# A change to a kernel

A Trainium2 kernel in raw Bass. Each change is traced through the code before it is run; then its result is given, and at the end why.

## The inputs

From the reference program:

~~~python
D_MODEL = 1024
BATCH = 1
SEQ = 256
DEPTH = 2
DEC_BATCH = 8
DEC_SEQ = 4
PAST_LEN = 2048
PAGE_SIZE = 128
CHUNK = 128
N_GROUPS_A = 8
D_A = 1024
GROUP_A = D_A // N_GROUPS_A
D_B = 1024
CONV_W = 3
D_PLE = 256
N_KEYS = 128
N_EXPERTS = N_KEYS * N_KEYS
PEER_HEADS = 8
D_QUERY = 256
D_HALF = D_QUERY // 2
TOPK = 16
PEER_BLOCK = 256
EPS = 1e-6
D_IN = 2 * D_A + 3 * D_B + 2 * D_MODEL
kernel_name = 'hybrid_gmlp_shortconv_peer_decoder_step'
_drawn_inputs = setup_inputs
def setup_inputs(seed: int = 0) -> dict:
    key = jax.random.key(seed)
    ks = jax.random.split(key, 32)
    f32 = jnp.float32
    nrm = lambda k, s, sc: (jax.random.normal(k, s, f32) * sc).astype(f32)
    gain = lambda k, s: 1.0 + 0.02 * jax.random.normal(k, s, f32)
    return {
        'x_prompt': nrm(ks[0], (BATCH, SEQ, D_MODEL), 1.0),
        'x_sample': nrm(ks[1], (DEC_BATCH, DEC_SEQ, D_MODEL), 1.0),
        'state_conv': nrm(ks[2], (DEPTH, DEC_BATCH, CONV_W - 1, D_B), 1.0),
        'p_prompt': nrm(ks[3], (DEPTH, BATCH, SEQ, D_PLE), 1.0),
        'p_sample': nrm(ks[4], (DEPTH, DEC_BATCH, DEC_SEQ, D_PLE), 1.0),
        'ln1': gain(ks[5], (DEPTH, D_MODEL)),
        'w_in': nrm(ks[6], (DEPTH, D_MODEL, D_IN), D_MODEL ** -0.5),
        'ln_v': gain(ks[7], (DEPTH, D_A)),
        'w_s': nrm(ks[8], (DEPTH, N_GROUPS_A, CHUNK, CHUNK), CHUNK ** -0.5),
        'b_s': gain(ks[9], (DEPTH, N_GROUPS_A, CHUNK)),
        'conv_w': nrm(ks[10], (DEPTH, CONV_W, D_B), CONV_W ** -0.5),
        'w_a': nrm(ks[11], (DEPTH, D_A, D_MODEL), D_A ** -0.5),
        'w_b': nrm(ks[12], (DEPTH, D_B, D_MODEL), D_B ** -0.5),
        'w_o': nrm(ks[13], (DEPTH, D_MODEL, D_MODEL), D_MODEL ** -0.5),
        'ln2': gain(ks[14], (DEPTH, D_MODEL)),
        'w_q': nrm(ks[15], (DEPTH, D_MODEL, PEER_HEADS * D_QUERY), D_MODEL ** -0.5),
        'k1': nrm(ks[16], (DEPTH, N_KEYS, D_HALF), D_HALF ** -0.5),
        'k2': nrm(ks[17], (DEPTH, N_KEYS, D_HALF), D_HALF ** -0.5),
        'u_tab': nrm(ks[18], (DEPTH, N_EXPERTS, D_MODEL), D_MODEL ** -0.5),
        'v_tab': nrm(ks[19], (DEPTH, N_EXPERTS, D_MODEL), PEER_HEADS ** -0.5),
        'ln3': gain(ks[20], (DEPTH, D_MODEL)),
        'w_pg': nrm(ks[21], (DEPTH, D_MODEL, D_MODEL), D_MODEL ** -0.5),
        'w_ple': nrm(ks[22], (DEPTH, D_PLE, D_MODEL), D_PLE ** -0.5),
        'ln_f': gain(ks[23], (D_MODEL,)),
    }
def setup_inputs(seed=0):
    import zlib
    import numpy as np
    out = dict(_drawn_inputs(seed))
    spreads = {}
    factors = {'ln3': 19.532, 'ln_f': 8.435}
    for name, (base, spread) in spreads.items():
        noise = np.random.default_rng([zlib.crc32(name.encode()), seed]).standard_normal(out[name].shape)
        drawn = base * np.exp(spread * noise) if base else spread * noise
        out[name] = __import__('jax').numpy.asarray(drawn.astype(out[name].dtype))
    for name, factor in factors.items():
        out[name] = (out[name] * factor).astype(out[name].dtype)
    return out
~~~

## The kernel

This version passes the check below. Parts that the changes do not touch are left out, as marked.

~~~python
import concourse.bass as bass
from concourse import mybir
from contextlib import ExitStack
P = 128
DEPTH = 2
D = 1024
C = D // P
SEQ, DEC_B, DEC_S = 256, 8, 4
DEC = DEC_B * DEC_S
T = SEQ + DEC
CHUNK = 128
GROUPS = 8
HEADS = 8
KEYS = 128
TOPK = 16
D_PLE = 256
CP = D_PLE // P
EPS = 1e-6
TILES = SEQ // P
PER_BLOCK = P // DEC
S_BLOCKS = HEADS // PER_BLOCK
BLOCKS = S_BLOCKS + TILES * HEADS
PAIRS = BLOCKS // 2
PICKS = S_BLOCKS * TOPK
RING = 3
N_EXPERTS = KEYS * KEYS
W_SCALE = 32768.0
W_TINY = 2.0 ** -24
EXT = 2 + SEQ + DEC_B * (2 + DEC_S)
SEGS = ["v", "u", "c", "x", "b", "ga", "gb"]
Q_A = 14
Q_B = 16
Q_O = 18
Q_Q = 20
Q_U = 24
Q_V = Q_U + KEYS // 4
Q_PLE = Q_V + KEYS // 4
Q_PG = Q_PLE + 1
QUADS = Q_PG + 2
UNITS = 4 * QUADS
U_MIX = 16
GROUP = 4
N_GROUPS = SEQ // GROUP
PER_QUAD = N_GROUPS // U_MIX
U_ONLY = 3
U_TOP = KEYS // 4 - U_ONLY - U_MIX
N_FINE = 4 * (U_TOP + U_ONLY)
LOWS = KEYS + 1
E_MIX = 4 * (U_TOP + U_ONLY)
EVACS = UNITS - KEYS - 2 * 4
NORMS = 4
SQUARES = 4 * C
V_BANK = [0, 1, 2, 3, 5, 6, 7, 4]
OUT_BANK = [4, 5, 6, 7, 2, 3, 4, 5]
PLE_BANK = [0, 0, 6, 2]
GATE_BANK = [0, 1, 2, 3, 5, 6, 7, 3]
PREPS = 8 * C + CP
T_OPS = 4 * C
HALF = KEYS // 8
X_UNITS = C * T // SEQ
X_UPS = 2 * C
# ... lines 62 to 65 left out
ALU = mybir.AluOpType
ACT = mybir.ActivationFunctionType
AX = mybir.AxisListType
LOWEST = -3.0e38
def hybrid_trunk(nc, stream, u_rows, x_in, pe_in, conv_in, gains_in, ws_in, ws_blk_in, bias_in, keys_in,
                 y_out, conv_out, v_out):
    ctx = ExitStack()
    with ctx:
        def sb(name, shape, dt, where=ctx):
            return where.enter_context(nc.sbuf_tensor(name, shape, dt))
        def sem(name):
            return ctx.enter_context(nc.semaphore(name))
# ... lines 78 to 81 left out
        h_lo = sb("h_lo", [P, C, T], F32R)
        gains = sb("gains", [P, DEPTH, 8, C], F32)
        iota = sb("iota", [P, P], F32)
        ident = sb("ident", [P, P], F32)
# ... lines 86 to 99 left out
        z = sb("z", [P, 7 * C, T], F32, front)
        t_op = sb("t_op", [P, C, T], F32, front)
        b_hi = sb("b_hi", [P, C, T], F32R, front)
        b_lo = sb("b_lo", [P, C, T], F32R, front)
        ext = sb("ext", [P, C, EXT], F32, front)
        root = sb("root", [P, T], F32, front)
        mixer = ExitStack()
        v_tok = sb("v_tok", [P, 3, D], F32, mixer)
# ... lines 108 to 111 left out
        after = sb("after", [P, C, 2 + 2 * DEC_B], F32, mixer)
# ... lines 113 to 149 left out
        ps = ctx.enter_context(nc.psum_tensor("ps", [P, 8, 512], F32))
# ... lines 151 to 153 left out
        def small(at, n):
            return ps[:, 6, at:at + n]
# ... lines 156 to 160 left out
        x_keep = nc.dram_tensor("x_keep", (P, C * T), F32, kind="Internal").ap()
# ... lines 162 to 176 left out
        mixw_ok = sem("mixw_ok")
        pe_got = sem("pe_got")
        keys_got = sem("keys_got")
        kept = sem("kept")
        back = sem("back")
        out_v = sem("out_v")
        out_c = sem("out_c")
        out_y = sem("out_y")
        sq_ok = sem("sq_ok")
        sum_ok = sem("sum_ok")
        ss_ok = sem("ss_ok")
        rt_ok = sem("rt_ok")
        t_ok = sem("t_ok")
        conv_ok = sem("conv_ok")
        op_hi = sem("op_hi")
        op_lo = sem("op_lo")
        plus = sem("plus")
        scaled = sem("scaled")
        sig = sem("sig")
        tr_ok = sem("tr_ok")
        tok_ok = sem("tok_ok")
        s_ok = sem("s_ok")
        s_used = sem("s_used")
        s_sum = sem("s_sum")
        part_hi = sem("part_hi")
        sq_dve = sem("sq_dve")
        sq_last = sem("sq_last")
        x_up = sem("x_up")
        cx_ok = sem("cx_ok")
        after_ok = sem("after_ok")
        tap_ok = [sem(f"tap_ok{k}") for k in range(3)]
        sc_ok = sem("sc_ok")
        sc_in = sem("sc_in")
        top_ok = sem("top_ok")
        ex_ok = sem("ex_ok")
        rt_w = sem("rt_w")
        rT_ok = sem("rT_ok")
        rT_in = sem("rT_in")
        hot_eq = sem("hot_eq")
        hot_up = sem("hot_up")
        hot_low = sem("hot_low")
        g_ok = sem("g_ok")
        g_used = sem("g_used")
        iota_ok = sem("iota_ok")
        au_ok = sem("au_ok")
        ones_ok = sem("ones_ok")
        m_hi = sem("m_hi")
        m_lo = sem("m_lo")
        fold_ok = sem("fold_ok")
        copies_ok = sem("copies_ok")
        xs_ok = sem("xs_ok")
        v_tile = sem("v_tile")
        v_half = sem("v_half")
        v_hi = sem("v_hi")
        v_lo = sem("v_lo")
# ... lines 232 to 236 left out
        ring_used = sem("ring_used")
        dots_ok = sem("dots_ok")
        gelu_s = sem("gelu_s")
        share_ok = sem("share_ok")
        block = ctx.enter_context(nc.Block())
        def flat(ap):
            return ap.rearrange("p a b -> p (a b)")
        def sample(ap):
            return ap.rearrange("p c (b s) -> p c b s", b=DEC_B)
        def unit_ap(tensor, k):
            return tensor[:, bass.ds(k, 1), :].rearrange("p o n -> p (o n)")
        @block.sync
        def _(sp):
            quads = stream.rearrange("(q j) p n -> j q p n", j=4)
            sp.dma_start(gains[:, :, :, :], gains_in).then_inc(gains_got, 16)
            sp.dma_start(raw[:, 0, :], quads[0, 0]).then_inc(raw_in[0], 16)
            for c in range(0, C, 2):
                sp.dma_start(x[:, c:c + 2, :], x_in[:, c:c + 2, :]).then_inc(x_got[c // 2], 16)
            for j in range(1, 4):
                sp.dma_start(raw[:, j, :], quads[j, 0]).then_inc(raw_in[j], 16)
            with sp.Fori(1, DEPTH * QUADS) as q:
                free = [sp.snap(q * 4 + (j - 3)) for j in range(4)]
                for j in range(4):
                    src = quads[j][bass.ds(q, 1)].rearrange("o p n -> (o p) n")
                    sp.wait_ge(lo, free[j])
                    sp.dma_start(raw[:, j, :], src).then_inc(raw_in[j], 16)
            for c in range(0, C, 2):
                sp.wait_ge(t_ok, DEPTH * T_OPS + c + 2)
                sp.dma_start(y_out[:, c:c + 2, :], t_op[:, c:c + 2, :]).then_inc(out_y, 16)
        @block.gpsimd
        def _(pool):
            v_rows = stream.rearrange("k p n -> (k p) n")
            pool.iota(iota[:, :], [[1, P]], base=0, channel_multiplier=0,
                      allow_small_or_imprecise_dtypes=True).then_inc(const_pool, 1)
            pool.wait_ge(const_dve, 3)
            pool.affine_select(ident[:, :], ident[:, :], [[-1, P]], ALU.is_equal, 0.0, base=0,
                               channel_multiplier=1).then_inc(const_pool, 1)
            def sum_chunks(n, direct=0):
                acc = sq[:, 0, :]
                for k in range(1, C - direct):
                    pool.wait_ge(sq_ok, n + k + 1)
                    a = pool.tensor_tensor(acc, acc, sq[:, k, :], ALU.add)
                    if k < C - direct - 1:
                        pool.drain()
                a.then_inc(sum_ok, 1)
            for L in range(DEPTH):
                sum_chunks(L * SQUARES)
                pool.wait_ge(x_up, L * X_UPS + C)
                pool.sem_inc(passed, 1)
                pool.memset(ws_blk[:, :, :], 0.0)
                pool.drain()
                pool.dma_start(ws[:, :, :], ws_in[bass.ds(L, 1)].rearrange("o p g t -> (o p) g t")
                               ).then_inc(mixw_got, 16)
                pool.dma_start(bias[:, :, :], bias_in[bass.ds(L, 1)].rearrange("o p g t -> (o p) g t")).then_inc(mixw_got, 16)
                pool.dma_start(prev[:, :, :, :].rearrange("p c b s -> p (c b s)"),
# ... lines 292 to 306 left out
                sum_chunks(L * SQUARES + C)
                pool.wait_ge(t_ok, L * T_OPS + 2 * C)
                pool.sem_inc(passed, 1)
                pool.dma_start(v_out[bass.ds(L, 1)].rearrange("o p c t -> (o p) c t"),
                               t_op[:, :, SEQ:T]).then_inc(out_v, 16)
                pool.wait_ge(conv_got, L * 32 + 32)
                pool.sem_inc(passed, 1)
# ... lines 314 to 327 left out
                pool.dma_start(conv_out[bass.ds(L, 1)].rearrange("o p c s -> (o p) (c s)"),
                               flat(after[:, :, :])).then_inc(out_c, 16)
                pool.wait_ge(t_ok, L * T_OPS + 3 * C)
                pool.sem_inc(passed, 1)
                pool.dma_start(keys[:, :, :], keys_in[bass.ds(L, 1)].rearrange("o p h k -> (o p) h k")
# ... lines 333 to 340 left out
                def lower(k, lo_col, hi_col):
                    return pool.tensor_tensor(w_lo[:, k % 2, lo_col:hi_col], raw[:, k, lo_col:hi_col],
                                              w_hi[:, k % 2, lo_col:hi_col].bitcast(F32), ALU.subtract)
# ... lines 344 to 349 left out
                def gather(k):
                    table, at = (u_rows, 0) if k < PICKS else (v_rows, 1)
                    if k >= RING:
                        pool.wait_ge(ring_used, L * (2 * PICKS) + (k - RING + 1))
                        pool.sem_inc(passed, 1)
                    pool.indirect_dma_start(ring[k % RING], None, table,
                                            bass.IndirectOffsetOnAxis(ap=rows[:, at, k % PICKS:k % PICKS + 1], axis=0)
                                            ).then_inc(ring_in[k % RING], 16)
                pool.wait_ge(rows_ok, L + 1)
                pool.sem_inc(passed, 1)
                for k in range(RING - 1):
                    gather(k)
                def lower_unit(q, j):
                    pool.wait_ge(hi, L * UNITS + q * 4 + (j + 3))
                    lower((j + 2) % 4, 0, D // 2).then_inc(lo_half, 1)
                    lower((j + 2) % 4, D // 2, D).then_inc(lo, 1)
                with pool.Fori(Q_V - U_MIX, Q_V - 1) as q:
                    for j in range(4):
                        lower_unit(q, j)
                for j in range(3):
                    lower_unit(Q_V - 1, j)
                pool.wait_ge(evac, L * EVACS + (4 + 4 * Q_V))
                pool.sem_inc(passed, 1)
                pool.dma_start(pe_op[:, :, :], pe_in[bass.ds(L, 1)].rearrange("o p c t -> (o p) c t")
                               ).then_inc(pe_got, 16)
                for k in range(RING - 1, 2 * PICKS):
                    gather(k)
                    if k == PICKS:
                        pool.wait_ge(m_lo, L * KEYS + X_UNITS)
                        pool.sem_inc(passed, 1)
                        pool.dma_start(flat(x[:, :, :]), x_keep).then_inc(back, 16)
                pool.drain()
                sum_chunks(L * SQUARES + 3 * C, direct=C // 2)
            pool.wait_ge(out_v, 16 * DEPTH)
            pool.wait_ge(out_c, 16 * DEPTH)
            pool.wait_ge(kept, 16 * DEPTH)
            pool.wait_ge(out_y, 16 * C // 2)
        @block.scalar
        def _(act):
            for _ in range(4):
                act.nop().then_inc(evac, 1)
            act.wait_ge(const_dve, 3)
            def squares(c):
                act.activation(sq[:, c, :], x[:, c, :], ACT.Square).then_inc(sq_ok, 1)
            act.activation(spare[:, :], eps[:, :], ACT.Copy)
            act.wait_ge(raw_in[0], 16)
            act.activation(w_hi[:, 0, :], raw[:, 0, :], ACT.Copy).then_inc(hi, 1)
            act.wait_ge(gains_got, 16)
            for c in range(C):
                act.wait_ge(x_got[c // 2], 16)
                act.activation(h_hi[:, c, :], x[:, c, :], ACT.Copy, scale=gains[:, 0, 0, c:c + 1]).then_inc(op_hi, 1)
            act.wait_ge(raw_in[1], 16)
            act.activation(w_hi[:, 1, :], raw[:, 1, :], ACT.Copy).then_inc(hi, 1)
            for c in range(C):
                squares(c)
            for L in range(DEPTH):
                q0 = L * QUADS
                u0 = L * UNITS
                def split(q, j):
                    act.wait_ge(raw_in[j], (q0 + q) * 16 + 16)
                    act.activation(w_hi[:, j % 2, :], raw[:, j, :], ACT.Copy).then_inc(hi, 1)
                def split_ple(j):
                    act.wait_ge(raw_in[j], (q0 + Q_PLE) * 16 + 16)
                    act.activation(w_hi[:, j % 2, 0:D // 2], raw[:, j, 0:D // 2], ACT.Copy).then_inc(hi, 1)
                def segment(q_first, quads, evacuate):
                    with act.Fori(0, quads) as i:
                        for j in range(4):
                            act.wait_ge(mm, u0 + i * 4 + (4 * q_first + j + 1))
                            evacuate(i, j).then_inc(evac, 1)
                            split(i + (q_first + (j + 2) // 4), (j + 2) % 4)
# ... lines 420 to 435 left out
                def fine_segment(first, quads, beside=None):
                    with act.Fori(first, first + quads) as i:
                        fine_quad(i, beside)
                def bring_table(func):
                    act.activation(spare[:, :], eps[:, :], func)
                def mean_root(n):
                    bring_table(ACT.Sqrt)
                    act.wait_ge(ss_ok, L * NORMS + n)
                    act.activation(root[:, :], ps[:, 4, 0:T], ACT.Sqrt, bias=eps[:, 0:1],
                                   scale=1.0 / D).then_inc(rt_ok, 1)
                def upper(dst, src, scale=1.0):
                    act.activation(dst, src, ACT.Copy, scale=scale).then_inc(op_hi, 1)
                def gain(kind, c):
                    return gains[:, :, :, :].rearrange("p l k c -> p (l k c)")[:, bass.ds(L * (8 * C) + kind * C + c, 1)]
                def emptied(n):
                    act.wait_ge(evac, L * EVACS + (n + 5))
                def to_z(first, func):
                    def evacuate(i, j):
                        return act.activation(unit_ap(z, i * 4 + (first + j)), ps[:, j, 0:T], func)
                    return evacuate
                def step(q, j):
                    act.wait_ge(mm, u0 + q * 4 + (j + 1))
                    split(q + (j + 2) // 4, (j + 2) % 4)
                def gelu(n):
                    emptied(n)
                    return act.activation(unit_ap(z, n), unit_ap(z, n), ACT.Gelu_apprx_tanh)
# ... lines 462 to 470 left out
                with act.Fori(0, 2) as i:
                    for j in range(4):
                        step(i + 2, j)
                        act.wait_ge(t_ok, L * T_OPS + i * 4 + (j + 1))
                        upper(unit_ap(b_hi, i * 4 + j), unit_ap(t_op, i * 4 + j))
                        gelu(i * 4 + (8 + j))
                        act.activation(unit_ap(sq, i * 4 + j), unit_ap(z, i * 4 + j), ACT.Square).then_inc(sq_ok, 1)
# ... lines 478 to 485 left out
                def to_rows(k):
                    act.wait_ge(tr_ok, L * 3 + (k + 1))
                    for half in range(2):
                        rows = P if k < 2 else DEC
                        a = act.activation(v_tok[0:rows, k, half * 512:half * 512 + 512],
                                           ps[0:rows, 4 + (2 * k + half) % 4, :], ACT.Copy)
                    a.then_inc(tok_ok, 1)
# ... lines 493 to 497 left out
                def mixed(c):
                    act.wait_ge(s_used, L * GROUPS + (c + 1))
                    upper(h_hi[:, c, :], z[:, 8 + c, :])
                def first_tap(c):
                    if c == C - 1:
                        act.wait_ge(op_lo, L * PREPS + (2 * C + 1))
                        act.sem_inc(passed, 1)
                    act.wait_ge(cx_ok, L * C + (c + 1))
                    act.activation(conv[:, c, 0:EXT - 2], ext[:, c, 0:EXT - 2], ACT.Copy, scale=taps[:, 0, c:c + 1]
                                   ).then_inc(tap_ok[0], 1)
# ... lines 508 to 529 left out
                with act.Fori(0, 2) as i:
                    for j in range(4):
                        step(i + Q_B, j)
                        act.wait_ge(t_ok, L * T_OPS + i * 4 + (2 * C + j + 1))
                        upper(unit_ap(h_hi, i * 4 + j), unit_ap(t_op, i * 4 + j))
                for c in range(C):
# ... lines 536 to 547 left out
                with act.Fori(0, 2) as i:
                    for j in range(4):
                        step(i + (Q_Q + 1), j)
                        act.wait_ge(t_ok, L * T_OPS + i * 4 + (3 * C + j + 1))
                        upper(unit_ap(h_hi, i * 4 + j), unit_ap(t_op, i * 4 + j))
                for b in range(PER_BLOCK):
# ... lines 554 to 569 left out
                def one_tiles(e, n):
                    return act.activation(mat[:, bass.ds(e, n), :].rearrange("p o t -> p (o t)"),
                                          ones[:, 0:1].to_broadcast([P, n * SEQ]), ACT.Copy)
# ... lines 573 to 581 left out
                def low_halves(g, b, of):
                    act.wait_ge(hot_up, L * N_GROUPS + g + 1)
                    for t in of:
                        act.activation(hots[b][:, 2, t, :], hots[b][:, 0, t, :], ACT.Copy,
                                       scale=routeT[:, 3, bass.ds(g * GROUP + t, 1)]).then_inc(hot_low, 1)
                def mixing_gelu(j):
                    act.activation(ps[:, j, 0:SEQ], ps[:, j, 0:SEQ], ACT.Gelu_apprx_tanh).then_inc(au_ok, 1)
                def mat_upper(e, j):
                    act.activation(h_hi[:, j, 0:SEQ], unit_ap(mat, e), ACT.Copy).then_inc(m_hi, 1)
                def rest_of_ones(u, j):
                    if j == 2:
                        act.wait_ge(rT_in, L + 1)
                        low_halves(0, 0, range(GROUP))
                    one_tiles((u - (E_MIX - 4)) * below + E_MIX, below)
# ... lines 596 to 618 left out
                def expert_quads(first, last):
                    with act.Fori(first, last) as i:
                        for j in range(4):
                            k = (j + 2) % 4
                            act.wait_ge(v_half, L * KEYS + i * 4 + (j + 1))
                            act.wait_ge(raw_in[k], (q0 + i) * 16 + (16 * (Q_V + (j + 2) // 4) + 16))
                            act.activation(w_hi[:, k % 2, 0:D // 2], raw[:, k, 0:D // 2], ACT.Copy).then_inc(v_hi, 1)
                            mat_upper(i * 4 + (j + 3), (j + 3) % 4)
                            act.wait_ge(mm, u0 + i * 4 + (4 * Q_V + j + 1))
                            act.activation(w_hi[:, k % 2, D // 2:D], raw[:, k, D // 2:D], ACT.Copy).then_inc(hi, 1)
# ... lines 629 to 635 left out
                def unit_done(q, j):
                    act.wait_ge(mm, u0 + (q * 4 + j + 1))
                def keep_sum(tile, half):
                    act.activation(v_sum[:, tile, half * 512:half * 512 + 512], ps[:, 4 + 2 * tile + half, :], ACT.Copy,
                                   scale=1.0 / W_SCALE).then_inc(sum_act, 1)
                for j in range(2):
                    act.wait_ge(v_half, L * KEYS + (KEYS - 3 + j))
# ... lines 643 to 657 left out
                def gained(c):
                    act.wait_ge(x_up, L * X_UPS + (C + c + 1))
                    upper(b_hi[:, c, :], x[:, c, :], gain(3, c))
                def keep_ple(j):
                    for k in range(2):
                        a = act.activation(z[:, 2 * j + k, :], ps[:, PLE_BANK[j] + k, 0:T], ACT.Copy)
                    a.then_inc(evac, 1)
                def gate_upper(j):
                    act.wait_ge(raw_in[j], (q0 + Q_PG) * 16 + 16)
                    act.activation(w_hi[:, j, D // 2:D], raw[:, j, D // 2:D], ACT.Copy).then_inc(part_hi, 1)
                def gate_rest(j):
                    unit_done(Q_PLE, j + 2)
                    act.activation(w_hi[:, j, 0:D // 2], raw[:, j, 0:D // 2], ACT.Copy).then_inc(hi, 1)
# ... lines 671 to 691 left out
                def sigmoid(c):
                    act.wait_ge(scaled, L * C + (c + 1))
                    act.activation(ps[:, GATE_BANK[c], 0:T], ps[:, GATE_BANK[c], 0:T], ACT.Sigmoid).then_inc(sig, 1)
                def next_operand(c):
                    act.wait_ge(x_up, L * X_UPS + (2 * C + c + 1))
                    if L < DEPTH - 1:
                        upper(h_hi[:, c, :], x[:, c, :], gain(7, c))
                    squares(c)
                step(Q_PG, 0)
                step(Q_PG, 1)
                mean_root(4)
                step(Q_PG, 2)
                sigmoid(0)
                sigmoid(1)
                next_operand(0)
                step(Q_PG, 3)
                sigmoid(2)
                next_operand(1)
                step(Q_PG + 1, 0)
                sigmoid(3)
                sigmoid(4)
                next_operand(2)
                for c in range(5, C):
                    if c == 5 or L < DEPTH - 1:
                        step(Q_PG + 1, c - 4)
                    sigmoid(c)
                    next_operand(c - 2)
                next_operand(C - 2)
                if L < DEPTH - 1:
                    next_operand(C - 1)
            act.activation(spare[:, :], eps[:, :], ACT.Sqrt)
            act.wait_ge(ss_ok, DEPTH * NORMS + 1)
            act.activation(root[:, :], ps[:, 4, 0:T], ACT.Sqrt, bias=eps[:, 0:1], scale=1.0 / D).then_inc(rt_ok, 1)
        @block.vector
        def _(dve):
            dve.memset(ones[:, :], 1.0).then_inc(const_dve, 1)
            dve.memset(ident[:, :], 1.0).then_inc(const_dve, 1)
            dve.memset(eps[:, :], EPS).then_inc(const_dve, 1)
            for _ in range(2):
                dve.nop().then_inc(g_used, 1)
            dve.wait_ge(gains_got, 16)
            dve.sem_inc(x_up, C)
            def first_lower(j):
                dve.wait_ge(hi, j + 1)
                dve.tensor_tensor(w_lo[:, j, :], raw[:, j, :], w_hi[:, j, :].bitcast(F32),
                                  ALU.subtract).then_inc(lo, 1)
            first_lower(0)
            for c in range(C):
                dve.wait_ge(op_hi, c + 1)
                dve.scalar_tensor_tensor(out=h_lo[:, c, :], in0=x[:, c, :], scalar=gains[:, 0, 0, c:c + 1],
                                         in1=h_hi[:, c, :].bitcast(F32), op0=ALU.mult, op1=ALU.subtract
                                         ).then_inc(op_lo, 1)
            first_lower(1)
            dve.wait_ge(const_pool, 2)
            dve.tensor_tensor(fold[:, :], ident[:, 0:DEC], ident[:, DEC:2 * DEC], ALU.add)
            dve.drain()
            for b in range(2, PER_BLOCK):
                dve.tensor_tensor(fold[:, :], fold[:, :], ident[:, b * DEC:b * DEC + DEC], ALU.add)
                dve.drain()
            dve.memset(row_base[:, 0:1], 0.0)
            dve.memset(row_base[:, 1:2], 4.0 * Q_V * P)
            dve.drain().then_inc(fold_ok, 1)
            for L in range(DEPTH):
                u0 = L * UNITS
                def split(q, j):
                    dve.wait_ge(hi, u0 + q * 4 + (j + 1))
                    dve.tensor_tensor(w_lo[:, j % 2, :], raw[:, j, :], w_hi[:, j % 2, :].bitcast(F32),
                                      ALU.subtract).then_inc(lo, 1)
                def ahead(q, j):
                    split(q + (j + 2) // 4, (j + 2) % 4)
                def segment(q_first, quads):
                    dve.sem_inc(passed, 1)
                    with dve.Fori(0, quads) as i:
                        for j in range(4):
                            ahead(i + q_first, j)
                def gain(kind, c):
                    return gains[:, :, :, :].rearrange("p l k c -> p (l k c)")[:, bass.ds(L * (8 * C) + kind * C + c, 1)]
                def evacuated(quads):
                    dve.wait_ge(evac, L * EVACS + (4 + 4 * quads))
                def inverse_root(n):
                    dve.wait_ge(rt_ok, L * NORMS + n)
                    dve.reciprocal(root[:, :], root[:, :])
                    dve.drain()
                def normalised(kind, c, src):
                    dve.scalar_tensor_tensor(out=unit_ap(t_op, c), in0=unit_ap(src, c), scalar=gain(kind, c),
                                             in1=root[:, :], op0=ALU.mult, op1=ALU.mult).then_inc(t_ok, 1)
                def lower(n, c, hi_of, lo_of, src):
                    dve.wait_ge(op_hi, L * PREPS + n + 1)
                    dve.tensor_tensor(unit_ap(lo_of, c), unit_ap(src, c), unit_ap(hi_of, c).bitcast(F32),
                                      ALU.subtract).then_inc(op_lo, 1)
                def lower_scaled(n, c, kind, hi_of, lo_of):
                    dve.wait_ge(op_hi, L * PREPS + n + 1)
                    dve.scalar_tensor_tensor(out=lo_of[:, c, :], in0=x[:, c, :], scalar=gain(kind, c),
                                             in1=hi_of[:, c, :].bitcast(F32), op0=ALU.mult, op1=ALU.subtract
                                             ).then_inc(op_lo, 1)
                def evacuate(q, j, dst, factor):
                    dve.wait_ge(mm, u0 + q * 4 + (j + 1))
                    dve.tensor_tensor(dst, ps[:, j, 0:T], factor, ALU.mult).then_inc(evac, 1)
                def first_v(n):
                    dve.wait_ge(mm, u0 + (n + 1))
                    dve.tensor_tensor(z[:, n, :], ps[:, V_BANK[n], 0:T], root[:, :], ALU.mult).then_inc(evac, 1)
                for n in range(3):
                    ahead(0, n)
# ... lines 795 to 805 left out
                for i in range(2):
                    for j in range(4):
                        evacuate(i + 2, j, unit_ap(z, i * 4 + (8 + j)), root[:, :])
                        normalised(0, i * 4 + j, x)
                        if i * 4 + j < C - 1:
                            ahead(i + 2, j)
                        lower(i * 4 + (C + j), i * 4 + j, b_hi, b_lo, t_op)
                ahead(3, 3)
                ahead(4, 0)
# ... lines 815 to 822 left out
                def biased(g):
                    dve.wait_ge(s_ok, L * GROUPS + (g + 1))
                    dve.tensor_tensor(ps[:, 4 + g % 4, 0:T], ps[:, 4 + g % 4, 0:T], bias[:, g, :],
                                      ALU.add).then_inc(s_sum, 1)
                def spatial(g):
                    dve.wait_ge(s_sum, L * GROUPS + (g + 1))
                    dve.tensor_tensor(z[:, 8 + g, :], ps[:, 4 + g % 4, 0:T], z[:, 8 + g, :],
                                      ALU.mult).then_inc(s_used, 1)
                def mixed_lower(c):
                    dve.wait_ge(op_hi, L * PREPS + (2 * C + c + 1))
                    dve.tensor_tensor(h_lo[:, c, :], z[:, 8 + c, :], h_hi[:, c, :].bitcast(F32),
                                      ALU.subtract).then_inc(op_lo, 1)
                def tap(k, c):
                    dve.wait_ge(tap_ok[k - 1], L * C + (c + 1))
                    dve.scalar_tensor_tensor(out=conv[:, c, 0:EXT - 2], in0=ext[:, c, k:EXT - 2 + k],
                                             scalar=taps[:, k, c:c + 1], in1=conv[:, c, 0:EXT - 2],
                                             op0=ALU.mult, op1=ALU.add).then_inc(tap_ok[k], 1)
                def conv_gate(c):
                    dve.wait_ge(tap_ok[2], L * C + (c + 1))
                    dve.tensor_tensor(z[:, 32 + c, 0:SEQ], z[:, 32 + c, 0:SEQ], conv[:, c, 0:SEQ], ALU.mult)
                    dve.tensor_tensor(sample(z[:, 32:40, SEQ:T])[:, c, :, :], sample(z[:, 32:40, SEQ:T])[:, c, :, :],
                                      sample(conv[:, :, 2 + SEQ:EXT])[:, c, :, 0:DEC_S], ALU.mult).then_inc(conv_ok, 1)
# ... lines 845 to 884 left out
                with dve.Fori(0, 2) as i:
                    for j in range(4):
                        evacuate(i + Q_B, j, unit_ap(t_op, i * 4 + j), unit_ap(z, i * 4 + (48 + j)))
                        dve.wait_ge(evac, L * EVACS + i * 4 + (4 * Q_B + j + 5))
                        dve.tensor_tensor(unit_ap(t_op, i * 4 + j), unit_ap(t_op, i * 4 + j),
                                          unit_ap(z, i * 4 + (40 + j)), ALU.add).then_inc(t_ok, 1)
                        ahead(i + Q_B, j)
                        lower(i * 4 + (4 * C + j), i * 4 + j, h_hi, h_lo, t_op)
# ... lines 893 to 1009 left out
                def matches(g, b):
                    grid = [P, 2, GROUP, P]
                    dve.tensor_tensor(hots[b][:, 0:2, :, :], iota_ps.unsqueeze(1).unsqueeze(1).to_broadcast(grid),
                                      routeT[:, 0:2, bass.ds(g * GROUP, GROUP)].unsqueeze(3).to_broadcast(grid),
                                      ALU.is_equal).then_inc(hot_eq, 1)
                def shared(g, b):
                    dve.wait_ge(hot_eq, L * N_GROUPS + g + 1)
                    dve.tensor_tensor(hots[b][:, 0, :, :], hots[b][:, 0, :, :],
                                      share_ps[:, bass.ds(g * GROUP, GROUP)].unsqueeze(2).to_broadcast([P, GROUP, P]),
                                      ALU.mult).then_inc(hot_up, 1)
# ... lines 1020 to 1048 left out
                def last_tile():
                    dve.wait_ge(au_ok, (L + 1) * (4 * U_MIX))
                    dve.wait_ge(g_used, (L + 1) * N_GROUPS + 2)
                    tile = mat[:, KEYS - 1, :]
                    dve.tensor_tensor(tile, tile, ps[:, 3, 0:SEQ], ALU.mult).then_inc(evac, 1)
                def mat_lower(e, j):
                    dve.wait_ge(m_hi, L * KEYS + e + 1)
                    dve.tensor_tensor(h_lo[:, j, 0:SEQ], unit_ap(mat, e), h_hi[:, j, 0:SEQ].bitcast(F32),
                                      ALU.subtract).then_inc(m_lo, 1)
# ... lines 1058 to 1068 left out
                def lower_half(u, half, ready, done):
                    k = (u + 2) % 4
                    at = half * (D // 2)
                    ready()
                    dve.tensor_tensor(w_lo[:, k % 2, at:at + D // 2], raw[:, k, at:at + D // 2],
                                      w_hi[:, k % 2, at:at + D // 2].bitcast(F32), ALU.subtract).then_inc(done, 1)
                def first_half(u):
                    lower_half(u, 0, lambda: dve.wait_ge(v_hi, L * (KEYS - 2) + (u + 1)), v_lo)
                def second_half(u):
                    lower_half(u, 1, lambda: dve.wait_ge(hi, u0 + (4 * Q_V + u + 3)), lo)
                def landed(k):
                    before = (2 * PICKS - k % RING + RING - 1) // RING
                    dve.wait_ge(ring_in[k % RING], L * (16 * before) + 16 * (k // RING + 1))
                def dot(k):
                    landed(k)
                    dve.tensor_tensor_reduce(out=ring[k % RING], in0=ring[k % RING], in1=xs[:, :], scale=1.0,
                                             scalar=0.0, op0=ALU.mult, op1=ALU.add, accum_out=act_s[:, k:k + 1]
                                             ).then_inc(ring_used, 1)
                def weighted(k):
                    landed(k)
                    w = act_s[:, k - PICKS:k - PICKS + 1]
                    if k == PICKS:
                        dve.tensor_scalar(acc[:, :], ring[k % RING], w, None, ALU.mult).then_inc(ring_used, 1)
                    else:
                        dve.wait_ge(ring_used, L * (2 * PICKS) + k)
                        dve.scalar_tensor_tensor(out=acc[:, :], in0=ring[k % RING], scalar=w, in1=acc[:, :],
                                                 op0=ALU.mult, op1=ALU.add).then_inc(ring_used, 1)
# ... lines 1096 to 1115 left out
                def ahead_ple(j):
                    dve.wait_ge(hi, u0 + (4 * Q_PLE + j + 1))
                    dve.tensor_tensor(w_lo[:, j % 2, 0:D // 2], raw[:, j, 0:D // 2],
                                      w_hi[:, j % 2, 0:D // 2].bitcast(F32), ALU.subtract).then_inc(lo, 1)
                def add_experts(c):
                    dve.wait_ge(turned, L * C + (c + 1))
                    dve.tensor_tensor(x[:, c, :], x[:, c, :], ps[:, OUT_BANK[c], 0:T], ALU.add).then_inc(x_up, 1)
                def ple_lower(c):
                    lower_scaled(7 * C + CP + c, c, 3, b_hi, b_lo)
# ... lines 1125 to 1147 left out
                def gate_lower(j):
                    dve.wait_ge(part_hi, L * 2 + (j + 1))
                    dve.tensor_tensor(w_lo[:, j, D // 2:D], raw[:, j, D // 2:D],
                                      w_hi[:, j, D // 2:D].bitcast(F32), ALU.subtract)
                    dve.wait_ge(hi, u0 + (4 * Q_PG + j + 1))
                    dve.tensor_tensor(w_lo[:, j, 0:D // 2], raw[:, j, 0:D // 2],
                                      w_hi[:, j, 0:D // 2].bitcast(F32), ALU.subtract).then_inc(lo, 1)
# ... lines 1155 to 1162 left out
                gate_lower(1)
                dve.wait_ge(x_up, L * X_UPS + 2 * C)
                for c in range(C // 2, C):
                    dve.tensor_tensor(sq[:, c, :], x[:, c, :], x[:, c, :], ALU.mult).then_inc(sq_dve, 1)
                def scale(c):
                    dve.wait_ge(mm, u0 + (Q_PG * 4 + c + 1))
                    dve.tensor_tensor(ps[:, GATE_BANK[c], 0:T], ps[:, GATE_BANK[c], 0:T], root[:, :], ALU.mult).then_inc(scaled, 1)
                def gate(c):
                    dve.wait_ge(sig, L * C + (c + 1))
                    dve.tensor_tensor(ps[:, GATE_BANK[c], 0:T], ps[:, GATE_BANK[c], 0:T], z[:, c, :], ALU.mult).then_inc(plus, 1)
                def add_gated(c):
                    dve.wait_ge(plus, L * C + (c + 1))
                    dve.tensor_tensor(x[:, c, :], x[:, c, :], ps[:, GATE_BANK[c], 0:T], ALU.add).then_inc(x_up, 1)
                def next_lower(c):
                    if L < DEPTH - 1:
                        lower_scaled(8 * C + CP + c, c, 7, h_hi, h_lo)
                ahead(Q_PG, 0)
                ahead(Q_PG, 1)
                inverse_root(4)
                scale(0)
                scale(1)
                ahead(Q_PG, 2)
                gate(0)
                add_gated(0)
                scale(2)
                gate(1)
                add_gated(1)
                next_lower(0)
                for c in (3, 4):
                    scale(c)
                    ahead(Q_PG + c // 4, c % 4)
                    gate(c - 1)
                    add_gated(c - 1)
                    next_lower(c - 2)
                for c in (5, 6):
                    scale(c)
                    gate(c - 1)
                    add_gated(c - 1)
                    if c == 5 or L < DEPTH - 1:
                        ahead(Q_PG + c // 4, c % 4)
                    next_lower(c - 2)
                scale(C - 1)
                gate(C - 2)
                add_gated(C - 2)
                if L < DEPTH - 1:
                    ahead(Q_PG + 1, 3)
                gate(C - 1)
                add_gated(C - 1)
                next_lower(C - 3)
                next_lower(C - 2)
                next_lower(C - 1)
            dve.wait_ge(x_up, DEPTH * X_UPS + C)
            dve.tensor_tensor(sq[:, C - 1, :], x[:, C - 1, :], x[:, C - 1, :], ALU.mult).then_inc(sq_last, 1)
            dve.wait_ge(rt_ok, DEPTH * NORMS + 1)
            dve.reciprocal(root[:, :], root[:, :])
            dve.drain()
            for c in range(C):
                dve.scalar_tensor_tensor(out=t_op[:, c, :], in0=x[:, c, :], scalar=gains[:, DEPTH - 1, 7, c:c + 1],
                                         in1=root[:, :], op0=ALU.mult, op1=ALU.mult).then_inc(t_ok, 1)
        @block.tensor
        def _(pe):
            pe.wait_ge(const_dve, 3)
            pe.wait_ge(const_pool, 2)
            def sum_squares(n, direct=0):
                pe.wait_ge(sum_ok, n)
                m = pe.matmul(ps[:, 4, 0:T], ones[:, :], sq[:, 0, :], start=True, stop=(direct == 0))
                if direct:
                    pe.wait_ge(sq_dve, direct * ((n + NORMS - 1) // NORMS))
                for c in range(C - direct, C):
                    m = pe.matmul(ps[:, 4, 0:T], ones[:, :], sq[:, c, :], start=False, stop=(c == C - 1))
                m.then_inc(ss_ok, 1)
            for L in range(DEPTH):
                u0 = L * UNITS
                e0 = L * EVACS
                def product(out, j, col, rhs_hi, rhs_lo, first, last):
                    wh = w_hi[:, j % 2, col:col + P]
                    wl = w_lo[:, j % 2, col:col + P]
                    pe.matmul(out, wh, rhs_hi, start=first, stop=False)
                    pe.matmul(out, wh, rhs_lo, start=False, stop=False)
                    return pe.matmul(out, wl, rhs_hi, start=False, stop=last)
                def unit(q, j, evac_q, a_hi, a_lo):
                    pe.wait_ge(lo, u0 + q * 4 + (j + 1))
                    pe.wait_ge(evac, e0 + evac_q * 4 + (j + 1))
                    for c in range(C):
                        m = product(ps[:, j, 0:T], j, c * P, a_hi[:, c, :], a_lo[:, c, :], c == 0, c == C - 1)
                    m.then_inc(mm, 1)
                def segment(q_first, quads, a_hi=h_hi, a_lo=h_lo, skipped=0):
                    pe.sem_inc(passed, 1)
                    with pe.Fori(0, quads) as i:
                        for j in range(4):
                            unit(i + q_first, j, i + (q_first - skipped), a_hi, a_lo)
                def operand(n):
                    pe.wait_ge(op_lo, L * PREPS + n)
                def first_quad(q, n, skipped=0, a_hi=h_hi, a_lo=h_lo, squares=None,
                               order=range(C), until=(0, 0, 0, 0), squares_at=1, direct=0, after=0):
                    for j in range(after, 4):
# ... lines 1259 to 1261 left out
                        if q == 0:
                            pe.wait_ge(x_up, L * X_UPS + (j + 1 if j < 3 else C))
                        else:
                            pe.wait_ge(evac, e0 + ((q - skipped) * 4 + j + 1))
                        for k, c in enumerate(order):
# ... lines 1267 to 1272 left out
                def unit_pair():
                    for j, chunks in ((0, range(5)), (1, range(3)), (0, range(5, C)), (1, range(3, C))):
                        pe.wait_ge(lo, u0 + (j + 1))
                        pe.wait_ge(x_up, L * X_UPS + (j + 1))
                        for c in chunks:
                            if j == 0:
                                operand(c + 1)
                            m = product(ps[:, j, 0:T], j, c * P, h_hi[:, c, :], h_lo[:, c, :], c == 0, c == C - 1)
                        if chunks[-1] == C - 1:
                            m.then_inc(mm, 1)
                if L:
                    unit_pair()
                first_quad(0, 0, squares=1, squares_at=2, after=2 if L else 0)
                for j in range(4):
                    pe.wait_ge(lo, u0 + (4 + j + 1))
# ... lines 1288 to 1295 left out
                segment(5, 1, b_hi, b_lo)
                pe.wait_ge(t_ok, L * T_OPS + 2 * C)
                def turn_rows(k):
                    n = P if k < 2 else DEC
                    if k == 2:
                        pe.wait_ge(tok_ok, L * 3 + 1)
                    for c in range(C):
                        m = pe.transpose(ps[0:n, 4 + (2 * k + c // 4) % 4, c % 4 * P:c % 4 * P + P],
                                         t_op[:, c, k * P:k * P + n], ident[:, :])
                    m.then_inc(tr_ok, 1)
                turn_rows(0)
# ... lines 1307 to 1312 left out
                def spatial(g):
                    if g >= 4:
                        pe.wait_ge(s_used, L * GROUPS + (g - 3))
                    out = ps[:, 4 + g % 4, 0:T]
                    for k in range(2):
                        pe.matmul(out[:, k * P:k * P + P], v_tok[:, k, g * P:g * P + P], ws[:, g, :],
                                  start=True, stop=True)
                    pe.matmul(out[:, SEQ:T], v_tok[0:DEC, 2, g * P:g * P + P], ws_blk[:, g, :],
                              start=True, stop=True).then_inc(s_ok, 1)
# ... lines 1322 to 1436 left out
                def ple_unit(j):
                    pe.wait_ge(lo, u0 + (4 * Q_PLE + j + 1))
                    for k in range(2):
                        for c in range(CP):
                            m = product(ps[:, PLE_BANK[j] + k, 0:T], j, (k * CP + c) * P,
                                        h_hi[:, 4 + c, :], h_lo[:, 4 + c, :], c == 0, c == CP - 1)
                    m.then_inc(mm, 1)
                def ple_kept(j):
                    pe.wait_ge(evac, e0 + (4 * (Q_PLE - KEYS // 4) + j + 5))
                def turn(c):
                    out = ps[:, OUT_BANK[c], :]
                    for tile in range(TILES):
                        pe.transpose(out[:, tile * P:tile * P + P], v_sum[:, tile, c * P:c * P + P], ident[:, :])
                    pe.matmul(out[:, SEQ:T], acc[:, c * P:c * P + P], fold[:, :], start=True, stop=True
                              ).then_inc(turned, 1)
# ... lines 1452 to 1461 left out
                for c in (6, 7):
                    pe.wait_ge(x_up, L * X_UPS + (C + c - 5))
                    turn(c)
                pe.wait_ge(x_up, L * X_UPS + (C + 4))
                ple_unit(2)
                pe.wait_ge(x_up, L * X_UPS + (C + 6))
                ple_unit(3)
                first_quad(Q_PG, 7 * C + CP, skipped=KEYS // 4, a_hi=b_hi, a_lo=b_lo, squares=4, until=(2, 0, 4, 0), direct=C // 2)
                for j in range(4):
                    pe.wait_ge(lo, u0 + (4 * (Q_PG + 1) + j + 1))
                    if j == 0:
                        pe.wait_ge(x_up, L * X_UPS + 2 * C)
                    if j == 3:
                        pe.wait_ge(x_up, L * X_UPS + (2 * C + 4))
                    for c in range(C):
                        m = product(ps[:, GATE_BANK[4 + j], 0:T], j, c * P, b_hi[:, c, :], b_lo[:, c, :], c == 0, c == C - 1)
# ... lines 1478 to 1485 left out
def kernel(x_prompt, x_sample, state_conv, p_prompt, p_sample, ln1, w_in, ln_v, w_s, b_s, conv_w, w_a, w_b,
# ... lines 1487 to 1490 left out
    def lay(a):
        return np.ascontiguousarray(np.asarray(a))
    def tiles(w):
        w = np.asarray(w)
        k, n = w.shape
        return w.reshape(k // P, P, n // P, P).transpose(2, 1, 0, 3).reshape(n // P, P, k)
# ... lines 1497 to 1516 left out
    def tokens(prompt, sample):
        f = prompt.shape[-1]
        a = np.concatenate([np.asarray(prompt).reshape(SEQ, f), np.asarray(sample).reshape(DEC, f)])
        return lay(a.T.reshape(f // P, P, T).transpose(1, 0, 2))
    def per_feature(a):
        return np.asarray(a).reshape(C, P).T
    gains = np.empty((P, DEPTH, 8, C), np.float32)
# ... lines 1524 to 1545 left out
    ins = [nc.dram_tensor(n, a.shape, F32, kind="ExternalInput").ap() for n, a in arrays.items()]
    shapes = {"y_out": (P, C, T), "conv_out": (DEPTH, P, C, 2 + 2 * DEC_B),
              "v_out": (DEPTH, P, C, DEC)}
    outs = [nc.dram_tensor(n, sh, F32, kind="ExternalOutput").ap() for n, sh in shapes.items()]
# ... lines 1550 to 1552 left out
    after = got["conv_out"]
# ... lines 1554 to 1558 left out
~~~

## The check

Each version is built for the chip and then run in the instruction-level simulator with its race detector on. The run must end, and the outputs must be finite and agree with the reference within bounds. A version can fail by a data race, a semaphore race, a deadlock, NaN or inf, wrong values, a read of memory that it has not written, or a refusal by the build. The simulator fills memory that was never written with NaN and refuses most reads of bytes that still belong to an earlier tile.

## Change 1, to the kernel above

~~~diff
--- before.py
+++ after.py
@@ -201,6 +201,9 @@
         part_hi = sem("part_hi")
         sq_dve = sem("sq_dve")
         sq_last = sem("sq_last")
+        inv_ok = sem("inv_ok")
+        scaled_x = sem("scaled_x")
+        t_pool = sem("t_pool")
         x_up = sem("x_up")
         cx_ok = sem("cx_ok")
         after_ok = sem("after_ok")
@@ -261,7 +264,10 @@
                     sp.wait_ge(lo, free[j])
                     sp.dma_start(raw[:, j, :], src).then_inc(raw_in[j], 16)
             for c in range(0, C, 2):
-                sp.wait_ge(t_ok, DEPTH * T_OPS + c + 2)
+                if c < C - 2:
+                    sp.wait_ge(t_ok, DEPTH * T_OPS + c + 2)
+                else:
+                    sp.wait_ge(t_pool, 2)
                 sp.dma_start(y_out[:, c:c + 2, :], t_op[:, c:c + 2, :]).then_inc(out_y, 16)
         @block.gpsimd
         def _(pool):
@@ -380,6 +386,10 @@
                         pool.dma_start(flat(x[:, :, :]), x_keep).then_inc(back, 16)
                 pool.drain()
                 sum_chunks(L * SQUARES + 3 * C, direct=C // 2)
+            pool.wait_ge(scaled_x, 2)
+            pool.wait_ge(inv_ok, 1)
+            for c in range(C - 2, C):
+                pool.tensor_tensor(t_op[:, c, :], t_op[:, c, :], root[:, :], ALU.mult).then_inc(t_pool, 1)
             pool.wait_ge(out_v, 16 * DEPTH)
             pool.wait_ge(out_c, 16 * DEPTH)
             pool.wait_ge(kept, 16 * DEPTH)
@@ -722,6 +732,10 @@
             act.activation(spare[:, :], eps[:, :], ACT.Sqrt)
             act.wait_ge(ss_ok, DEPTH * NORMS + 1)
             act.activation(root[:, :], ps[:, 4, 0:T], ACT.Sqrt, bias=eps[:, 0:1], scale=1.0 / D).then_inc(rt_ok, 1)
+            act.wait_ge(x_up, DEPTH * X_UPS + C)
+            for c in range(C - 2, C):
+                act.activation(t_op[:, c, :], x[:, c, :], ACT.Copy, scale=gains[:, DEPTH - 1, 7, c:c + 1]
+                               ).then_inc(scaled_x, 1)
         @block.vector
         def _(dve):
             dve.memset(ones[:, :], 1.0).then_inc(const_dve, 1)
@@ -1214,9 +1228,9 @@
             dve.wait_ge(x_up, DEPTH * X_UPS + C)
             dve.tensor_tensor(sq[:, C - 1, :], x[:, C - 1, :], x[:, C - 1, :], ALU.mult).then_inc(sq_last, 1)
             dve.wait_ge(rt_ok, DEPTH * NORMS + 1)
-            dve.reciprocal(root[:, :], root[:, :])
+            dve.reciprocal(root[:, :], root[:, :]).then_inc(inv_ok, 1)
             dve.drain()
-            for c in range(C):
+            for c in range(C - 2):
                 dve.scalar_tensor_tensor(out=t_op[:, c, :], in0=x[:, c, :], scalar=gains[:, DEPTH - 1, 7, c:c + 1],
                                          in1=root[:, :], op0=ALU.mult, op1=ALU.mult).then_inc(t_ok, 1)
         @block.tensor
~~~

### Trace

1. The diff, in order.
 - Semaphores: `inv_ok`, `scaled_x` and `t_pool` are created.
 - Sync engine: the last store, c = 6, waits `t_pool` >= 2 instead of `t_ok`. Stores c = 0, 2, 4 keep `t_ok`.
 - GpSimd: after the layer loop it waits `scaled_x` >= 2 and `inv_ok` >= 1, then multiplies `t_op[:, 6, :]` and `t_op[:, 7, :]` in place by `root`, incrementing `t_pool`.
 - ScalarE: after the last `root` write it waits `x_up`, then writes `t_op[:, 6:8, :]` from `x` with scale `gains[:, 1, 7, c]`, incrementing `scaled_x`.
 - VectorE: the final reciprocal increments `inv_ok`, and the final loop runs c = 0..5 instead of 0..7.
 - No tile, PSUM bank or shape is added.

2. Semaphores. Three are added. The Trainium skill gives 256 hardware semaphores per NeuronCore, of which some are reserved. The printed list is a few dozen names plus one short list (three `tap_ok`), and the left-out declaration lines are fewer. Three more do not approach the limit.

3. Store waits. `T_OPS` = 4*8 = 32, so `DEPTH * T_OPS` = 64. Stores c = 0, 2, 4 wait `t_ok` >= 66, 68, 70. The VectorE loop now gives increments 65..70, one per chunk 0..5. Store c = 4 needs 70 and gets it from chunk 5. Could any waiter still want 71 or 72? The only printed wait above 64 is this one, and its c = 6 case is replaced. Within the layers the largest printed index is `L * T_OPS + 4 * C` = 64 at L = 1. Closed.

4. The `x_up` threshold on ScalarE: `act.wait_ge(x_up, DEPTH * X_UPS + C)` is 2*16 + 8 = 40. `dve.sem_inc(x_up, C)` gives 8. Each layer adds 8 in `add_experts` and 8 in `add_gated`. After layer 0 the value is 24; after layer 1 it is 40. The 40th increment belongs to `add_gated(7)` of layer 1, as all are issued by VectorE in chunk order. Chunks 6 and 7 of `x` are therefore final when ScalarE reads them. The value cannot reach 40 earlier, since there are exactly 40 increments. VectorE itself waits on the same 40 before squaring chunk 7.

5. Who else touches `x` then? VectorE reads it for `sq[:, C - 1, :]` and for chunks 0..5. The `back` DMA writes `x` from `x_keep` in the middle of a layer, before that layer's expert additions. Only reads remain after 40.

6. Can ScalarE's early write to `t_op` meet an old reader or overlay? `t_op` belongs to `front`, whose bytes may be shared with expert-phase tiles; those declarations are left out. ScalarE reaches the write only after `ss_ok` >= 2*4 + 1 = 9, from the final PE sum, and after `x_up` = 40. `add_gated(7)` of layer 1 follows `plus`, which follows `sig`, which follows `scaled`, which follows the last gate product on PE. Expert matmuls and the turns precede these in PE order. Ring reads precede on VectorE; their gather DMAs were waited on in `landed`.

7. A specific old reader is the GpSimd `v_out` DMA of `t_op[:, :, SEQ:T]`, completing on `out_v`. Does ScalarE's write have to wait for it? In layer 1 VectorE writes `t_op` again in the `Q_B` loop with `evacuate(..., unit_ap(t_op, ...), ...)`. The overwrite in that same layer needs the DMA's end; the wait for it is in left-out lines. A VectorE wait there is inherited by ScalarE through `x_up` = 40. The printed code gives no instance of ScalarE lacking an order that the earlier VectorE overwrite needed.

8. Among the other readers of `t_op` in layer 1, ScalarE's `upper(unit_ap(b_hi, ...), unit_ap(t_op, ...))` and `upper(unit_ap(h_hi, ...), unit_ap(t_op, ...))` are on the same engine and their results were consumed via `op_hi`, `op_lo`, PE and VectorE. VectorE's `lower` reads precede `add_gated(7)`. `turn_rows` on PE precedes the final `ss_ok`. Closed for these.

9. ScalarE operand legality: `ACT.Copy` with `scale=gains[:, DEPTH - 1, 7, c:c + 1]` is a [128, 1] fp32 pointer, the form the first loop uses with `gains[:, 0, 0, c:c + 1]`. The Trainium skill describes scale as an immediate or per-partition pointer, and says copy appears in every table set, so the active Sqrt set is no obstacle. `gains` was loaded once under `gains_got`, which ScalarE waited on.

10. ScalarE to GpSimd. Each of two activations increments `scaled_x` on completion; the value 2 needs both, so both chunks are written before GpSimd reads. No other engine increments it, and nothing clears it. GpSimd then overwrites the same bytes in place, after the only writer.

11. `root`. ScalarE writes it and increments `rt_ok`; VectorE waits 9, then runs `dve.reciprocal(root[:, :], root[:, :]).then_inc(inv_ok, 1)`. GpSimd waits `inv_ok` >= 1, so it reads the reciprocal, not the square root. The increment is attached to the producing instruction, which is the completion signal. Could an earlier reciprocal raise `inv_ok`? `inverse_root` in the layers carries no such increment. VectorE still drains before its own chunks use `root`. Two engines reading `root` together do not race, and nothing writes it again.

12. GpSimd operands: `t_op` and `root` are fp32 SBUF tiles of [128, 288], with no PSUM operand. The two products touch disjoint chunks, and elementwise work stays on each core's own partitions, so the missing drain between them exposes no cross-core read. The port shared with VectorE only costs time.

13. GpSimd to store. `t_pool` goes 1, 2 from two instructions of one engine; the store needs both. SP then sends `t_op[:, 6:8, :]`. Nothing writes these chunks afterwards.

14. Deadlock? GpSimd now waits on ScalarE and VectorE before its last waits. Could ScalarE or VectorE need GpSimd past that point? ScalarE waits `ss_ok` 9 and `x_up` 40. The printed GpSimd code ends its sums inside the loop: the fourth sum of layer 1 comes before the new waits, and no `sum_chunks` follows the loop. The left-out PE end therefore gets no later GpSimd sum in the earlier version either. VectorE increments `sq_last` after `x_up` 40, independently of `scaled_x`. PE then gives `ss_ok`, ScalarE gives `rt_ok` and goes on to `scaled_x`, VectorE gives `inv_ok`, GpSimd gives `t_pool`, SP stores. The chain has no cycle.

15. Completion count: four stores give `out_y` 4*16 = 64, and `pool.wait_ge(out_y, 16 * C // 2)` is 64. GpSimd issues its products before that wait, so SP is not held by it.

16. Values: before, x*gain then *root in one VectorE instruction; now the same two products in the same order, with an fp32 store between. Both engines compute fp32. ScalarE's function is Copy, not an approximated one. `t_op` is F32, not F32R, so no split rounding enters. Chunks 0..5 unchanged; all eight are written exactly once and stored.

17. Weighing. No fault is found. The riskiest new access is ScalarE's write into `t_op[:, 6:8, :]`, possibly overlaid memory, ahead of VectorE's own final loop. It is closed by `act.wait_ge(x_up, DEPTH * X_UPS + C)` together with the preceding `ss_ok` wait. The second is GpSimd's read of `root`, closed by `inv_ok` on the reciprocal. The forecast is that this version passes; the residue is the left-out overlay and PE ending.

Verdict before the run: it passes the check (chance of passing: 93 in 100).

### Result

The version passed the check.

## Why change 1 passed

A near version failed with a data race:

~~~text
PsumBankConflict: PSUM bank conflict (core 0): DVE READ(ps) and the earlier Activation READ(ps) both use PSUM bank 5, partitions 0-31, and nothing orders them: the earlier instruction is Activation instruction #2677 and engine DVE is only synchronized with Activation instructions through #2674.
Prior Instruction I-4651 : ACT Activation wait:S[inv_ok]>=1 out=[dt.float32@root_set:[[288, 128], [1, 288]]] in=[dt.float32@ps_set+2560:[[4096, 128], [1, 288]], 0, 1, 0] func=ActivationFunctionType.Copy  update:S[inv_copy]++1
[cut]
~~~

From that version to this one:

~~~diff
--- before.py
+++ after.py
@@ -204,5 +204,4 @@
         inv_ok = sem("inv_ok")
         scaled_x = sem("scaled_x")
-        inv_copy = sem("inv_copy")
         t_pool = sem("t_pool")
         x_up = sem("x_up")
@@ -389,5 +388,5 @@
                 sum_chunks(L * SQUARES + 3 * C, direct=C // 2)
             pool.wait_ge(scaled_x, 2)
-            pool.wait_ge(inv_copy, 1)
+            pool.wait_ge(inv_ok, 1)
             for c in range(C - 2, C):
                 pool.tensor_tensor(t_op[:, c, :], t_op[:, c, :], root[:, :], ALU.mult).then_inc(t_pool, 1)
@@ -738,6 +737,4 @@
                 act.activation(t_op[:, c, :], x[:, c, :], ACT.Copy, scale=gains[:, DEPTH - 1, 7, c:c + 1]
                                ).then_inc(scaled_x, 1)
-            act.wait_ge(inv_ok, 1)
-            act.activation(root[:, :], ps[:, 5, 0:T], ACT.Copy).then_inc(inv_copy, 1)
         @block.vector
         def _(dve):
@@ -1232,9 +1229,9 @@
             dve.tensor_tensor(sq[:, C - 1, :], x[:, C - 1, :], x[:, C - 1, :], ALU.mult).then_inc(sq_last, 1)
             dve.wait_ge(rt_ok, DEPTH * NORMS + 1)
-            dve.reciprocal(ps[:, 5, 0:T], root[:, :]).then_inc(inv_ok, 1)
+            dve.reciprocal(root[:, :], root[:, :]).then_inc(inv_ok, 1)
             dve.drain()
             for c in range(C - 2):
                 dve.scalar_tensor_tensor(out=t_op[:, c, :], in0=x[:, c, :], scalar=gains[:, DEPTH - 1, 7, c:c + 1],
-                                         in1=ps[:, 5, 0:T], op0=ALU.mult, op1=ALU.mult).then_inc(t_ok, 1)
+                                         in1=root[:, :], op0=ALU.mult, op1=ALU.mult).then_inc(t_ok, 1)
         @block.tensor
         def _(pe):
~~~

The riskiest point is `root`, now shared. ScalarE writes it, VectorE inverts it in place, and GpSimd reads it for chunks 6 and 7. `dve.reciprocal(root[:, :], root[:, :]).then_inc(inv_ok, 1)` with `pool.wait_ge(inv_ok, 1)` orders that read after the reciprocal. `t_op` passes from ScalarE to GpSimd by `scaled_x` >= 2, and from GpSimd to the store by `t_pool` >= 2. ScalarE's two new activations read `x` only after `x_up` reaches 40.

In the near version the reciprocal went to `ps[:, 5, 0:T]`. ScalarE copied that bank into `root` after `inv_ok`, while VectorE's loop read the same bank as `in1`. The message shows two reads of bank 5, partitions 0-31, with VectorE synchronised only through Activation #2674 while the copy is #2677. Likely #2674 is the final Sqrt that raises `rt_ok`, followed by the two scalings. The message does not print the VectorE instruction; likely it is a `scalar_tensor_tensor` of that loop.

The deciding rule is in the message and in the Trainium skill's PSUM page: two engines on one bank and quadrant collide, reads against reads included. Keeping the inverse in SBUF leaves only two concurrent reads of `root`, with no PSUM bank between them. The skill's collision measurements are for the chip; neither version was run on one here.

The trace in hindsight. The forecast was right. Step 11 decided it: `inv_ok` sits on the reciprocal itself, and concurrent reads of `root` in SBUF do not race. Recounted: `x_up` 8 + 2*16 = 40, `t_ok` 65 to 70, `ss_ok` 9, `out_y` 64. One clause of step 16 is false: not all eight chunks are written exactly once, since chunks 6 and 7 are written by ScalarE and then again in place by GpSimd, as step 10 says; `scaled_x` orders the two writes, so the forecast does not turn on it. Step 6 rested on the left-out declarations of what overlays `front`, step 7 on a left-out wait for `out_v`, and step 14 on the unprinted end of the tensor code. The pass settles these three for the simulator only.

To carry over. When a final per-token factor is shared out to more engines, check which memory holds it: two engines that only read it still need an order if it lies in one PSUM bank and quadrant. A factor held in SBUF that nothing writes again, like `root` here, needs the producer's completion before each reader; here a wait on its increment (GpSimd's on `inv_ok`) and, on the producer's own engine, an explicit drain (VectorE's) are enough.
